# A change to a kernel

A Trainium2 kernel in Tile. Each change is traced through the code before it is run; then its result is given, and at the end why.

## The inputs

From the reference program:

~~~python
D_MODEL = 1024
BATCH = 1
SEQ = 1024
DEPTH = 1
CHUNK = 64
EPS = 1e-6
SSD_EXPAND = 2
SSD_INNER = SSD_EXPAND * D_MODEL
SSD_HEAD_DIM = 64
SSD_HEADS = SSD_INNER // SSD_HEAD_DIM
SSD_GROUPS = 4
SSD_HPG = SSD_HEADS // SSD_GROUPS
SSD_STATE = 128
SSD_CONV = 4
SSD_XBC = SSD_INNER + 2 * SSD_GROUPS * SSD_STATE
SCONV_DIM = D_MODEL
SCONV_K = 3
FFN_HIDDEN = ((8 * D_MODEL + 767) // 768) * 256
IN_SIZES = (SSD_INNER, SSD_XBC, SSD_HEADS, SCONV_DIM, SCONV_DIM, SCONV_DIM, D_MODEL, D_MODEL)
IN_DIM = sum(IN_SIZES)
IN_SPLITS = tuple(int(v) for v in np.cumsum(IN_SIZES)[:-1])
kernel_name = 'hybrid_ssd_shortconv_gated_block'
_drawn_inputs = setup_inputs
def setup_inputs(seed: int = 0) -> dict:
    key = jax.random.key(seed)
    ks = jax.random.split(key, 20)
    f32 = jnp.float32
    def nrm(k, shape, scale):
        return jax.random.normal(k, shape, f32) * scale
    x = jax.random.normal(ks[0], (BATCH, SEQ, D_MODEL), f32)
    dt_init = jnp.exp(jax.random.uniform(ks[5], (DEPTH, SSD_HEADS), f32, np.log(1e-3), np.log(1e-1)))
    dt_bias = dt_init + jnp.log(-jnp.expm1(-dt_init))
    return {
        'x': x,
        'norm_mix_w': 1.0 + nrm(ks[1], (DEPTH, D_MODEL), 0.05),
        'w_in': nrm(ks[2], (DEPTH, D_MODEL, IN_DIM), D_MODEL ** -0.5),
        'ssd_conv_w': nrm(ks[3], (DEPTH, SSD_CONV, SSD_XBC), SSD_CONV ** -0.5),
        'ssd_conv_b': nrm(ks[4], (DEPTH, SSD_XBC), 0.01),
        'dt_bias': dt_bias,
        'a_log': jnp.log(jax.random.uniform(ks[6], (DEPTH, SSD_HEADS), f32, 1.0, 16.0)),
        'd_skip': 1.0 + nrm(ks[7], (DEPTH, SSD_HEADS), 0.1),
        'ssd_norm_w': 1.0 + nrm(ks[8], (DEPTH, SSD_INNER), 0.05),
        'w_ssd_proj': nrm(ks[9], (DEPTH, SSD_INNER, D_MODEL), SSD_INNER ** -0.5),
        'sconv_w': nrm(ks[10], (DEPTH, SCONV_K, SCONV_DIM), SCONV_K ** -0.5),
        'w_sconv_proj': nrm(ks[11], (DEPTH, SCONV_DIM, D_MODEL), SCONV_DIM ** -0.5),
        'w_o': nrm(ks[12], (DEPTH, D_MODEL, D_MODEL), D_MODEL ** -0.5),
        'norm_ffn_w': 1.0 + nrm(ks[13], (DEPTH, D_MODEL), 0.05),
        'w_gate': nrm(ks[14], (DEPTH, D_MODEL, FFN_HIDDEN), D_MODEL ** -0.5),
        'w_up': nrm(ks[15], (DEPTH, D_MODEL, FFN_HIDDEN), D_MODEL ** -0.5),
        'w_down': nrm(ks[16], (DEPTH, FFN_HIDDEN, D_MODEL), FFN_HIDDEN ** -0.5),
        'final_norm_w': 1.0 + nrm(ks[17], (D_MODEL,), 0.05),
    }
def setup_inputs(seed=0):
    import zlib
    import numpy as np
    out = dict(_drawn_inputs(seed))
    spreads = {}
    factors = {'ssd_conv_b': 8.0}
    for name, (base, spread) in spreads.items():
        noise = np.random.default_rng([zlib.crc32(name.encode()), seed]).standard_normal(out[name].shape)
        drawn = base * np.exp(spread * noise) if base else spread * noise
        out[name] = __import__('jax').numpy.asarray(drawn.astype(out[name].dtype))
    for name, factor in factors.items():
        out[name] = (out[name] * factor).astype(out[name].dtype)
    return out
~~~

## The kernel

This version passes the check below. Parts that the changes do not touch are left out, as marked.

~~~python
from contextlib import ExitStack
import concourse.bass as bass
import concourse.tile as tile
from concourse import mybir
from concourse._compat import with_exitstack
from concourse.masks import make_identity, make_upper_triangular
F32 = mybir.dt.float32
F32R = mybir.dt.float32r
AF = mybir.ActivationFunctionType
ALU = mybir.AluOpType
P = 128
S = 1024
D = 1024
KT = D // P
NT = S // P
G = 4
HPG = 8
H = G * HPG
NS = 128
INNER = 2048
XBC0 = INNER
B0 = XBC0 + INNER
# ... lines 23 to 29 left out
FH = 2816
FT = FH // P
EPS = 1e-6
NPAGES = 46
@with_exitstack
def hybrid_block(ctx: ExitStack, tc: tile.TileContext, x, nmw, w_in, cw, cb, dtb, alog, dsk, snw,
                 wssd, scw, wsc, wo, nfw, wg, wu, wd, fnw, out):
    nc = tc.nc
    ET = mybir.EngineType
    ctx.enter_context(tc.manual_schedule(engines={ET.PE, ET.Activation, ET.DVE, ET.Pool, ET.SP}))
    x, w_in, out = x[0], w_in[0], out[0]
    wssd, wsc, wo, wg, wu, wd = wssd[0], wsc[0], wo[0], wg[0], wu[0], wd[0]
    cp = ctx.enter_context(tc.tile_pool(name="cp", bufs=1))
    pp = ctx.enter_context(tc.tile_pool(name="pp", bufs=NPAGES))
    sp = ctx.enter_context(tc.tile_pool(name="sp", bufs=2))
    pj = ctx.enter_context(tc.tile_pool(name="pj", bufs=2, space=bass.MemoryType.PSUM))
    sm = ctx.enter_context(tc.tile_pool(name="sm", bufs=4, space=bass.MemoryType.PSUM))
    dr = ctx.enter_context(tc.tile_pool(name="dr", bufs=1, space=bass.MemoryType.DRAM))
    cnt = [0]
    def nm(s):
        cnt[0] += 1
        return f"{s}_{cnt[0]}"
    def page(s, shape=(P, 1024), dt=F32):
        return pp.tile(list(shape), dt, tag="pg", name=nm(s))
    def bank(s):
        return sm.tile([P, 512], F32, tag="sm", name=nm(s))
    def wide(s):
        return pj.tile([P, 1024], F32, tag="pj", name=nm(s))
    def split(src, s, shape):
        hi = page(s + "h", shape, F32R)
        nc.scalar.activation(hi, src, AF.Copy)
        lo = page(s + "l", shape, F32R)
        nc.vector.tensor_sub(lo, src, hi.bitcast(F32))
        return hi, lo
    def mm3(o, lh, ll, rh, rl, first, last):
        nc.tensor.matmul(o, lh, rh, start=first, stop=False)
        nc.tensor.matmul(o, lh, rl, start=False, stop=False)
        nc.tensor.matmul(o, ll, rh, start=False, stop=last)
    ident = cp.tile([P, P], F32, name="ident")
    make_identity(nc, ident)
    caus = cp.tile([P, P], F32, name="caus")
    make_upper_triangular(nc, caus, val=1.0, diag=True)
    ones = cp.tile([P, 1], F32, name="ones")
    nc.vector.memset(ones, 1.0)
    epst = cp.tile([P, 1], F32, name="epst")
    nc.vector.memset(epst, EPS)
    def rstd_of(ssq, n, s):
        shp = list(ssq.shape)
        v = sp.tile(shp, F32, tag="rv", name=nm(s + "v"))
        nc.vector.tensor_scalar(v, ssq, 1.0 / n, EPS, op0=ALU.mult, op1=ALU.add)
        r = sp.tile(shp, F32, tag="rr", name=nm(s + "r"))
        nc.scalar.activation(r, v, AF.Sqrt)
        nc.vector.reciprocal(r, r)
        q = sp.tile(shp, F32, tag="rq", name=nm(s + "q"))
        nc.vector.tensor_mul(q, r, r)
        nc.vector.tensor_mul(q, q, v)
        nc.vector.tensor_scalar(q, q, -0.5, 1.5, op0=ALU.mult, op1=ALU.add)
        nc.vector.tensor_mul(r, r, q)
        return r
    def rows_sq_on(eng, acc, s):
        src, xn, ssq = acc
        i = len(xn)
        t, r = page(s + "n"), src[i]
        if eng == "v":
            nc.vector.scalar_tensor_tensor(t, r, 1.0, r, op0=ALU.mult, op1=ALU.mult, accum_out=ssq[:, i:i + 1])
        else:
            nc.scalar.activation(t, r, AF.Square, accum_out=ssq[:, i:i + 1])
        xn.append(t)
    def rows_acc(src, s):
        return src, [], sp.tile([P, len(src)], F32, tag="ssq", name=nm(s + "ss"))
    def rows_sq(src, s, engs="aaaa"):
        acc = rows_acc(src, s)
        for e in engs:
            rows_sq_on(e, acc, s)
        return acc
    def rows_scale(src, xn, ssq, act=(), pool=()):
        r = rstd_of(ssq, D, "n")
        for i in range(len(src)):
            if i in pool:
                nc.gpsimd.tensor_scalar(xn[i], src[i], r[:, i:i + 1], 1.0, op0=ALU.mult, op1=ALU.mult)
            elif i in act:
                nc.scalar.activation(xn[i], src[i], AF.Copy, scale=r[:, i:i + 1])
            else:
                nc.vector.tensor_scalar_mul(xn[i], src[i], r[:, i:i + 1])
        return xn
    def to_feature(rows, thi, tlo, half, wcol, nwide=0):
        o = slice(half * 512, half * 512 + 512)
        for k in range(KT):
            if k >= nwide:
                pt = bank("pt")
            else:
                if k % 2 == 0:
                    pw = wide("pt")
                pt = pw[:, (k % 2) * 512:(k % 2) * 512 + 512]
            for i in range(4):
                nc.tensor.transpose(pt[:, i * P:(i + 1) * P], rows[i][:, k * P:(k + 1) * P], ident)
            nc.scalar.activation(thi[k][:, o], pt, AF.Copy, scale=wcol[:, k:k + 1])
            nc.vector.scalar_tensor_tensor(tlo[k][:, o], pt, wcol[:, k:k + 1], thi[k][:, o].bitcast(F32),
                                           op0=ALU.mult, op1=ALU.subtract)
            yield
    class Slab:
        def __init__(self, src, shape, s="w"):
            self.src, self.shape, self.s = src, shape, s
            self.st = self.hl = None
        def load(self):
            if self.st is None:
                self.st = page(self.s + "s", self.shape)
                nc.sync.dma_start(self.st, self.src)
        def split(self):
            if self.hl is None:
                self.load()
                self.hl = split(self.st, self.s, self.shape)
                self.st = None
            return self.hl
    def wslab(w, c0, cols=P, r0=0):
        return Slab(w[r0:r0 + D, c0:c0 + cols].rearrange("(k p) f -> p k f", p=P), (P, KT, cols))
    def wrows(w, r0, n, c0, cols):
        return Slab(w[r0:r0 + n * P, c0:c0 + cols].rearrange("(k p) f -> p k f", p=P), (P, n, cols))
    side = []
    def pump(n=1):
        for _ in range(n):
            while side:
                try:
                    next(side[0])
                    break
                except StopIteration:
                    side.pop(0)
    def drain():
        while side:
            pump()
    LD, LS = 3, 1
    def run(jobs, nxt=()):
        slabs = [j[0] for j in jobs if j[0] is not None] + [j for j in nxt]
        i = -1
        for slab, pe, ev in jobs:
            if slab is None:
                pe()
                continue
            i += 1
            slab.split()
            for k in range(i + 1, min(i + 1 + LS, len(slabs))):
                slabs[k].split()
            for k in range(i + 1, min(i + 1 + LD, len(slabs))):
                slabs[k].load()
            wh, wl = slab.hl
            slab.hl = (None, None)
            ps = pe(wh, wl)
            del wh, wl
            if ev is not None:
                ev(ps)
    def feat_half(ps, wh, wl, act_hi, act_lo, hf, cols=P, ks=range(KT)):
        o = slice(hf * 512, hf * 512 + 512)
        for k in ks:
            mm3(ps[:cols, o], wh[:, k, :], wl[:, k, :], act_hi[k][:, o], act_lo[k][:, o], k == 0, k == KT - 1)
    def feat_pe(act_hi, act_lo):
        def f(wh, wl):
            ps = wide("pr")
            for hf in range(2):
                feat_half(ps, wh, wl, act_hi, act_lo, hf)
                pump()
            return ps
        return f
    def every(gen):
        for _ in gen:
            pass
    def first_two(ja, jb, act_hi, act_lo, cols_a, rows_late, wcol, ready, early=0):
        wa = ja[0].split()
        pa = wide("pr")
        feat_half(pa, *wa, act_hi, act_lo, 0, cols_a)
        wb = jb[0].split()
        rows = ready()
        pb = wide("pr")
        feat_half(pb, *wb, act_hi, act_lo, 0, ks=range(early))
        tf = to_feature(rows, act_hi, act_lo, 1, wcol)
        for k in range(KT):
            next(tf)
            if k >= KT - 4:
                kb = range(early + (k - KT + 4) * (KT - early) // 4, early + (k - KT + 5) * (KT - early) // 4)
                feat_half(pb, *wb, act_hi, act_lo, 0, ks=kb)
        every(tf)
        feat_half(pa, *wa, act_hi, act_lo, 1, cols_a)
        ja[0].hl = None
        for j in rows_late[:2]:
            j[0].load()
        rows_late[0][0].split()
        ja[2](pa)
        feat_half(pb, *wb, act_hi, act_lo, 1)
        jb[0].hl = None
        jb[2](pb)
    xt = [page("x") for _ in range(NT)]
    wdt_s, wb_s = wslab(w_in, DT0, H), wslab(w_in, B0)
    warm = cp.tile([P, 1], F32, name="warm")
# ... lines 222 to 224 left out
    ra = cp.tile([96, P], F32, name="ra")
    nc.sync.dma_start(ra, cw[0].rearrange("k (i p) -> (k i) p", p=P))
    rb = cp.tile([80, P], F32, name="rb")
# ... lines 228 to 236 left out
    d2 = cp.tile([16, 2], F32, name="d2")
    nc.sync.dma_start(d2, dsk.rearrange("o (i j) -> (o i) j", j=2))
    dtbc = cp.tile([H, 1], F32, name="dtbc")
    nc.sync.dma_start(dtbc, dtb.rearrange("o h -> h o"))
    al = cp.tile([H, 1], F32, name="al")
    nc.sync.dma_start(al, alog.rearrange("o h -> h o"))
    rd = cp.tile([16, 2, 64], F32, name="rd")
    cols = cp.tile([P, 192], F32, name="cols")
    cwc = lambda k, i: cols[:, k * 24 + i:k * 24 + i + 1]
    nmc = cols[:, 96:104]
    nfc = cols[:, 104:112]
# ... lines 248 to 251 left out
    ac_d = dr.tile([G, NT, HPG, P], F32, name="ac_d")
    e_d = dr.tile([G, NT, HPG, P], F32, name="e_d")
    y_d = [dr.tile([P, S], F32, name=f"y_d{i}") for i in range(16)]
    v_d = [dr.tile([P, S], F32, name=f"v_d{i}") for i in range(KT)]
    ga_d = [dr.tile([P, S], F32, name=f"ga_d{i}") for i in range(KT)]
    gb_d = [dr.tile([P, S], F32, name=f"gb_d{i}") for i in range(KT)]
    rs_d = [dr.tile([NT, P], F32, name=f"rs_d{i}") for i in range(G)]
    dtt = cp.tile([P, NT, H], F32, name="dtt")
    wdt = cp.tile([P, NT, H], F32, name="wdt")
    nac = cp.tile([P, NT, H], F32, name="nac")
    V = nc.vector
    def time_steps(ps):
        a = cp.tile([H, 1], F32, name="a")
# ... lines 265 to 270 left out
        nc.scalar.activation(e, e, AF.Exp, scale=-1.0)
# ... lines 272 to 275 left out
        nc.gpsimd.memset(ac.rearrange("h (c l) -> h c l", l=P)[:, :, 0:1], 0.0)
        def rest():
            yield
            V.tensor_scalar_add(r, e, 2.0)
# ... lines 280 to 321 left out
    def scan(g, bt, ct, xs, zy):
        hs = slice(g * HPG, (g + 1) * HPG)
        def prep(c):
            ab = page("ab", (P, HPG, P))
            nc.sync.dma_start(ab.rearrange("p h l -> p (h l)"),
                              ac_d[g, c].rearrange("h l -> (h l)").partition_broadcast(P))
            eb = cd = None
            if c > 0:
                eb = sp.tile([P, 4, P], F32, tag="eb", name=nm("eb"))
                for j in range(2):
                    nc.sync.dma_start(eb[64 * j:64 * j + 64, :, :],
                                      e_d[g, c].rearrange("(r j) l -> j r l", j=2)[j].partition_broadcast(64))
            return ab, eb
        def prep2(c, ab):
            cd = None
            if 0 < c < NT - 1:
                cd = sp.tile([P, HPG], F32, tag="cd", name=nm("cd"))
                nc.scalar.activation(cd, ab[:, :, P - 1], AF.Exp)
            for h in range(HPG):
                V.tensor_scalar(ab[:, h, :], ab[:, h, :], nac[:, c, g * HPG + h:g * HPG + h + 1], 0.0,
                                op0=ALU.add, op1=ALU.min)
            nc.scalar.activation(ab, ab, AF.Exp)
            return cd
        state = None
        nxt = prep(0)
        yield
        ncd = prep2(0, nxt[0])
        for c in range(NT):
# ... lines 350 to 364 left out
            if not last:
                V.tensor_mul(xx[:, 1], px3, wdt[:, c, hs].unsqueeze(2).to_broadcast([P, HPG, 64]))
                bh = sp.tile([P, P], F32R, tag="bh", name=nm("bh"))
# ... lines 368 to 372 left out
            cbm = sp.tile([P, P], F32, tag="cbm", name=nm("cbm"))
            V.tensor_mul(cbm, pcb[:, 0:P], caus)
            if not last:
                bl = sp.tile([P, P], F32R, tag="bl", name=nm("bl"))
# ... lines 377 to 379 left out
            if not last:
                ns = sp.tile([P, HPG * 64], F32, tag="st", name=nm("st"))
# ... lines 382 to 386 left out
            t = sp.tile([P, 4, P], F32, tag="t", name=nm("t"))
# ... lines 388 to 401 left out
            if not last:
                if c == 0:
                    nc.scalar.activation(ns, pst, AF.Copy)
                else:
                    V.tensor_add(ns, ns, pst)
                state = ns
# ... lines 408 to 410 left out
            for r in range(4):
                V.scalar_tensor_tensor(t[:, r, :], xs[r][:, cs], dkc(4 * g + r),
                                       t[:, r, :] if c > 0 else pdg[:, r * P:(r + 1) * P],
                                       op0=ALU.mult, op1=ALU.add)
            if not last:
                ncd = prep2(c + 1, nxt[0])
            for r in range(4):
                nc.gpsimd.tensor_mul(zy[r][:, cs], zy[r][:, cs], t[:, r, :])
            yield
        del bt, ct, xs
        yield
        sa = page("sa")
        nc.scalar.activation(sa, zy[0], AF.Square)
        yield
        for r in range(1, 4):
            sb = page("sb")
            nc.scalar.activation(sb, zy[r], AF.Square)
            V.tensor_add(sa, sa, sb)
            del sb
            yield
        yield
        pq = bank("pq")
        for c in range(NT):
            nc.tensor.matmul(pq[:, c:c + 1], sa[:, c * P:(c + 1) * P], ones, start=True, stop=True)
        rs = rstd_of(pq[:, 0:NT], INNER // G, "g")
        yield
        prt = bank("prt")
        nc.tensor.transpose(prt[:NT, :P], rs, ident)
        rst = sp.tile([NT, P], F32, tag="rst", name=nm("rst"))
        nc.scalar.activation(rst, prt[:NT, :P], AF.Copy)
        nc.sync.dma_start(rs_d[g], rst)
        rbc = page("rbc")
        nc.sync.dma_start(rbc, rs_d[g].rearrange("c l -> (c l)").partition_broadcast(P))
        yield
        yield
        for r in range(4):
            V.scalar_tensor_tensor(zy[r], zy[r], snc(4 * g + r), rbc, op0=ALU.mult, op1=ALU.mult)
            nc.sync.dma_start(y_d[4 * g + r], zy[r])
        yield
    def conv_silu(i, out_list):
        def f(ps):
            acc = page("cv")
            nc.scalar.activation(acc, ps, AF.Identity, bias=cbc(i), scale=cwc(3, i))
            for sh in (1, 2, 3):
                V.scalar_tensor_tensor(acc[:, sh:], ps[:, :S - sh], cwc(3 - sh, i), acc[:, sh:],
                                       op0=ALU.mult, op1=ALU.add)
            nc.scalar.activation(acc, acc, AF.Silu)
            out_list.append(acc)
        return f
    def silu_to(out_list):
        def f(ps):
            z = page("z")
            nc.scalar.activation(z, ps, AF.Silu)
            out_list.append(z)
        return f
    def gate_raw(dst):
        def f(ps):
            o = page("gt")
            nc.scalar.activation(o, ps, AF.Copy)
            nc.scalar.dma_start(dst, o)
        return f
    def short_conv(j):
        hold = []
        def f0(ps):
            sc = page("sc")
            nc.scalar.activation(sc, ps, AF.Copy)
            hold.append(sc)
        def f1(ps):
            sc = hold[0]
            V.tensor_mul(sc, ps, sc)
            v = page("v")
            nc.scalar.activation(v, sc, AF.Copy, scale=scc(2, j))
            for sh in (1, 2):
                V.scalar_tensor_tensor(v[:, sh:], sc[:, :S - sh], scc(2 - sh, j), v[:, sh:],
                                       op0=ALU.mult, op1=ALU.add)
            hold[0] = v
        def f2(ps):
            v = hold.pop()
            V.tensor_mul(v, ps, v)
            nc.sync.dma_start(v_d[j], v)
        return f0, f1, f2
    hhi = [page("hh", dt=F32R) for _ in range(KT)]
    hlo = [page("hl", dt=F32R) for _ in range(KT)]
    pe_in = feat_pe(hhi, hlo)
    jobs = [(wdt_s, None, time_steps)]
    filler = []
    for j in range(KT):
        f0, f1, f2 = short_conv(j)
        filler += [(wslab(w_in, SC0 + j * P), pe_in, f0), (wslab(w_in, SX0 + j * P), pe_in, f1),
                   (wslab(w_in, SB0 + j * P), pe_in, f2)]
    for j in range(KT):
        filler += [(wslab(w_in, GA0 + j * P), pe_in, gate_raw(ga_d[j])),
                   (wslab(w_in, GB0 + j * P), pe_in, gate_raw(gb_d[j]))]
    share = [8, 7, 7, 18]
    for g in range(G):
        lst, zs = [], []
        def z_last(ps, g=g, lst=lst, zs=zs):
            silu_to(zs)(ps)
            side.append(scan(g, lst[0], lst[1], lst[2:6], list(zs)))
            if g == G - 1:
                side.append(preload(0, early))
            del lst[:], zs[:]
        cs_ = [B0 + g * P, C0 + g * P] + [XBC0 + (4 * g + r) * P for r in range(4)]
        jobs += [(wb_s if c == B0 else wslab(w_in, c), pe_in, conv_silu((c - XBC0) // P, lst)) for c in cs_]
        zj = [(wslab(w_in, (4 * g + r) * P), pe_in, silu_to(zs) if r < 3 else z_last) for r in range(4)]
        if g == 0:
            for r in range(3):
# ... lines 518 to 523 left out
    def halves(src, q, o, s):
        st = page(s, hs2)
        for i in range(2):
            nc.sync.dma_start(st[:, i, :], src[2 * q + i][:, o])
        return st
    merge = [[], []]
    owed = []
    def settle():
        while owed:
            ms, q = owed.pop()
            ms[q] = split(ms[q], "m", hs2)
    mjobs = [[], []]
    ins = [None, None]
    def merge_jobs(tt):
        o = slice(tt * 512, tt * 512 + 512)
        ms = merge[tt]
        for j in range(KT):
            cur = {}
            def pa(wh, wl, part, cur=cur, j=j):
                if part == 0:
                    cur["ps"] = wide("mg")
                    gt = cur["gt"] = page("gg", hs2)
                    nc.sync.dma_start(gt[:, 0, :], ga_d[j][:, o])
                    nc.sync.dma_start(gt[:, 1, :], gb_d[j][:, o])
                if part == 2:
                    settle()
                    nc.scalar.activation(cur["gt"], cur["gt"], AF.Sigmoid)
                ys, vs = ins[tt]
                ps = cur["ps"]
                for k in range(8):
                    if part < 2:
                        q = part * 4 + k // 2
                        mm3(ps[:, 0:512], wh[:, k, :], wl[:, k, :], ys[q][0][:, k % 2, :], ys[q][1][:, k % 2, :],
                            part == 0 and k == 0, part == 1 and k == 7)
                    else:
                        mm3(ps[:, 512:1024], wh[:, k, :], wl[:, k, :], vs[k // 2][0][:, k % 2, :],
                            vs[k // 2][1][:, k % 2, :], k == 0, k == 7)
                    if k % 4 == 3:
                        pump()
            def ev(_, cur=cur, j=j):
                gt = cur["gt"]
                gf = gt.rearrange("p a l -> p (a l)")
                V.tensor_mul(gf, cur["ps"], gf)
                if j % 2 == 0:
                    ms.append(page("mf", hs2))
                V.tensor_add(ms[-1][:, j % 2, :], gt[:, 0, :], gt[:, 1, :])
                if j % 2 == 1:
                    owed.append((ms, j // 2))
                cur.clear()
                if j == KT - 1:
                    settle()
                    ins[tt] = None
            mjobs[tt] += [(wslab(wssd, j * P), lambda h, l, f=pa: f(h, l, 0), None),
                          (wslab(wsc, j * P), lambda h, l, f=pa: f(h, l, 2), None),
                          (wslab(wssd, j * P, r0=D), lambda h, l, f=pa: f(h, l, 1), ev)]
    merge_jobs(0)
    merge_jobs(1)
    h1 = [None] * NT
    ojobs = [[], []]
    sq1h = {}
    def out_jobs(tt):
        for n in range(2):
            no = slice(n * 512, n * 512 + 512)
            cur = {}
            for q in range(4):
                def pe(wh, wl, q=q, n=n, no=no, cur=cur):
                    if q == 0:
                        cur["pb"] = [bank("po") for _ in range(4)]
                        if n == 0:
                            for i in range(4 * tt, 4 * tt + 4):
                                h1[i] = page("h1")
                                nc.sync.dma_start(h1[i], x[i * P:(i + 1) * P, :])
                    pump()
                    mh, ml = merge[tt][q]
                    for kk in range(2):
                        for i in range(4):
                            io = slice(i * P, (i + 1) * P)
                            mm3(cur["pb"][i], mh[:, kk, io], ml[:, kk, io], wh[:, kk, :], wl[:, kk, :],
                                q == 0 and kk == 0, q == 3 and kk == 1)
                    if n == 1:
                        merge[tt][q] = None
                def ev(_, n=n, no=no, cur=cur):
                    for i in range(4):
                        V.tensor_add(h1[4 * tt + i][:, no], h1[4 * tt + i][:, no], cur["pb"][i])
                    cur.clear()
                    if tt == 1:
                        if n == 0:
                            sq1h["n"] = [page("hn") for _ in range(4)]
                            sq1h["s"] = cp.tile([P, 2, 4], F32, name="ssq1")
                        for i in range(4):
                            t, r, ac = sq1h["n"][i][:, no], h1[4 + i][:, no], sq1h["s"][:, n, i:i + 1]
                            if i % 2:
                                V.scalar_tensor_tensor(t, r, 1.0, r, op0=ALU.mult, op1=ALU.mult, accum_out=ac)
                            else:
                                nc.scalar.activation(t, r, AF.Square, accum_out=ac)
                ojobs[tt].append((wrows(wo, q * 256, 2, n * 512, 512), pe, ev if q == 3 else None))
    out_jobs(0)
    out_jobs(1)
    def preload(tt, parts):
        o = slice(tt * 512, tt * 512 + 512)
        if ins[tt] is None:
            ins[tt] = ([None] * 8, [None] * 4)
        ahead = None
        for p in list(parts) + [None]:
            st = p and halves((y_d, v_d)[p[0]], p[1], o, "yv"[p[0]])
            if ahead is not None:
                (kind, q), t = ahead
                ins[tt][kind][q] = split(t, "yv"[kind], hs2)
                del t
            ahead = p and (p, st)
            del st
            yield
    early = [(0, 0), (0, 1), (0, 2), (0, 3), (1, 0), (1, 1), (1, 2), (1, 3)]
    late = [(0, 4), (0, 5), (0, 6), (0, 7)]
    a0 = rows_sq(xt[0:4], "x", "avav")
    a1 = rows_acc(xt[4:8], "x")
    del xt
    pc = bank("pc")
    nc.tensor.transpose(pc[:, 0:96], ra, ident[:96, :96])
    nc.tensor.transpose(pc[:, 96:176], rb, ident[:80, :80])
    nc.vector.tensor_copy(cols[:, 0:176], pc[:, 0:176])
    r0 = rows_scale(*a0, act=(2,), pool=(3,))
    rows_sq_on("a", a1, "x")
    rows_sq_on("v", a1, "x")
    wdt_s.split()
    tf = to_feature(r0, hhi, hlo, 0, nmc)
    for _ in range(2):
        next(tf)
    rows_sq_on("a", a1, "x")
    rows_sq_on("v", a1, "x")
    for _ in range(4):
        next(tf)
    r1 = rows_scale(*a1, pool=(0, 1, 2))
    every(tf)
    del a0, r0, tf
    nc.vector.tensor_copy(rd, d2.unsqueeze(2).to_broadcast([16, 2, 64]))
    first_two(jobs[0], jobs[1], hhi, hlo, H, jobs[2:5], nmc, lambda: r1, early=3)
    del a1, r1
    pd2 = bank("pd2")
    nc.tensor.transpose(pd2[:, 0:16], rd.rearrange("a b c -> a (b c)"), ident[:16, :16])
    nc.vector.tensor_copy(cols[:, 176:192], pd2[:, 0:16])
    run(jobs[2:], [mjobs[0][i][0] for i in range(3)])
    drain()
    side.append(preload(0, late))
    pump(1)
    run(mjobs[0], [ojobs[0][i][0] for i in range(3)])
    side.append(preload(1, early))
    run(ojobs[0], [mjobs[1][i][0] for i in range(3)])
    drain()
    side.append(preload(1, late))
    pump(1)
    def norm0():
        for _ in range(6):
            yield
        norm0_rows.append(rows_sq(h1[0:4], "h"))
        yield
        norm0_rows[0] = rows_scale(*norm0_rows[0])
        yield
    norm0_rows = []
    side.append(norm0())
    run(mjobs[1], [ojobs[1][i][0] for i in range(3)])
    drain()
    h2hi = [page("gh", dt=F32R) for _ in range(KT)]
    h2lo = [page("gl", dt=F32R) for _ in range(KT)]
    side.append(to_feature(norm0_rows.pop(), h2hi, h2lo, 0, nfc, nwide=KT))
    fb = page("fb")
    nc.sync.dma_start(fb, fnw.partition_broadcast(P))
    fjobs = []
    pe_ff = feat_pe(h2hi, h2lo)
    chunks = [3] * 6 + [4]
    def ffn(chunk_i, f0, cn):
        us, wds, gu = [], [], []
        lastc = f0 + cn == FT
        for f in range(f0, f0 + cn):
            cur = {}
            wds_f = Slab(wd[f * P:(f + 1) * P, :], (P, D), "d")
            def ev_g(ps, cur=cur, wds_f=wds_f):
                wds_f.load()
                cur["sg"] = page("sg")
                nc.scalar.activation(cur["sg"], ps, AF.Silu)
            def ev_u(ps, cur=cur, wds_f=wds_f):
                sg = cur.pop("sg")
                V.tensor_mul(sg, ps, sg)
                if lastc:
                    wds.append(wds_f.split())
                us.append(split(sg, "fu", (P, S)))
                if not lastc:
                    wds.append(wds_f.split())
            gu += [(wslab(wg, f * P), pe_ff, ev_g), (wslab(wu, f * P), pe_ff, ev_u)]
        def finish(i, o, ssq):
            on_act = i == NT - 1
            if on_act:
                hf = page("hf", (P, 512))
                V.tensor_mul(hf, h1[i][:, 512:], fb[:, 512:])
            V.tensor_add(ssq[:, 0:1], ssq[:, 0:1], ssq[:, 1:2])
            r = rstd_of(ssq[:, 0:1], D, "f")
            for n in range(2):
                no = slice(n * 512, n * 512 + 512)
                if on_act and n == 1:
                    nc.scalar.activation(o[:, no], hf, AF.Copy, scale=r)
                else:
                    V.scalar_tensor_tensor(o[:, no], h1[i][:, no], r, fb[:, no], op0=ALU.mult, op1=ALU.mult)
                nc.sync.dma_start(out[i * P:(i + 1) * P, no], o[:, no])
        def pe_d():
            for i in range(NT):
                io = slice(i * P, (i + 1) * P)
                if lastc:
                    o, ssq = page("fo"), sp.tile([P, 2], F32, tag="fss", name=nm("fss"))
                pbs = [bank("pd"), bank("pd")]
                held = cn - 1 if lastc and i == 0 else cn
                for n, kk in [(n, k) for n in range(2) for k in range(held)] + \
                             [(n, k) for n in range(2) for k in range(held, cn)]:
                    no = slice(n * 512, n * 512 + 512)
                    mm3(pbs[n], us[kk][0][:, io], us[kk][1][:, io], wds[kk][0][:, no], wds[kk][1][:, no],
                        kk == 0, kk == cn - 1)
                for n in range(2):
                    no = slice(n * 512, n * 512 + 512)
                    pb = pbs[n]
                    V.tensor_add(h1[i][:, no], h1[i][:, no], pb)
                    if lastc:
                        nc.scalar.activation(o[:, no], h1[i][:, no], AF.Square, accum_out=ssq[:, n:n + 1])
                if lastc:
                    finish(i, o, ssq)
            us.clear()
            wds.clear()
        return gu, (None, pe_d, None)
    f0, prev = 0, None
    for ci, cn in enumerate(chunks):
        gu, dn = ffn(ci, f0, cn)
        fjobs += (gu[:1] + [prev] + gu[1:]) if ci else gu
        prev = dn
        f0 += cn
    fjobs.append(prev)
    def first_slabs():
        for j in fjobs[:2]:
            j[0].split()
            yield
    def late_rows():
        s2 = sq1h["s"]
        V.tensor_add(s2[:, 0, :], s2[:, 0, :], s2[:, 1, :])
        return rows_scale(h1[4:8], sq1h.pop("n"), s2[:, 0, :], act=(3,))
    side.append(first_slabs())
    run(ojobs[1], [fjobs[i][0] for i in range(2)])
    drain()
    first_two(fjobs[0], fjobs[1], h2hi, h2lo, P, fjobs[2:5], nfc, late_rows, early=3)
    run(fjobs[2:])
_INS = ['x', 'norm_mix_w', 'w_in', 'ssd_conv_w', 'ssd_conv_b', 'dt_bias', 'a_log', 'd_skip', 'ssd_norm_w',
        'w_ssd_proj', 'sconv_w', 'w_sconv_proj', 'w_o', 'norm_ffn_w', 'w_gate', 'w_up', 'w_down', 'final_norm_w']
_OUTS = [((1, 1024, 1024), 'float32')]
def kernel(**inputs):
    import numpy as _np
    import concourse.bacc as _bacc
    import concourse.tile as _tile
    from concourse import mybir as _mybir
    from concourse.bass_utils import run_bass_kernel_spmd as _run
    nc = _bacc.Bacc("TRN2", target_bir_lowering=False, num_devices=1)
    arrays, args = {}, []
    for name in _INS:
        a = _np.ascontiguousarray(inputs[name])
        arrays[f"in_{name}_dram"] = a
        args.append(nc.dram_tensor(f"in_{name}_dram", a.shape, _mybir.dt.from_np(a.dtype), kind="ExternalInput").ap())
    for i, (shape, dtype) in enumerate(_OUTS):
        dt = _mybir.dt.from_np(_np.dtype(dtype))
        args.append(nc.dram_tensor(f"out_{i}_dram", shape, dt, kind="ExternalOutput").ap())
    with _tile.TileContext(nc) as tc:
        hybrid_block(tc, *args)
    r = _run(nc, [arrays], core_ids=[0])
    return r.results[0]["out_0_dram"]
~~~

## The check

Each version is built for the chip and then run in the instruction-level simulator with its race detector on. The run must end, and the outputs must be finite and agree with the reference within bounds. A version can fail by a data race, a semaphore race, a deadlock, NaN or inf, wrong values, a read of memory that it has not written, or a refusal by the build. The simulator fills memory that was never written with NaN and refuses most reads of bytes that still belong to an earlier tile. Tile gives a tile its slot at its first write; tiles of one tag take their slots in the order in which the code first writes them, while other ready work may be reordered; a deadlock over slots is found when the kernel is built.

## Change 1, to the kernel above

~~~diff
--- before.py
+++ after.py
@@ -635,6 +635,295 @@
             yield
     early = [(0, 0), (0, 1), (0, 2), (0, 3), (1, 0), (1, 1), (1, 2), (1, 3)]
     late = [(0, 4), (0, 5), (0, 6), (0, 7)]
+    FU = FT // 2
+    HB = (P, 2, 512)
+    h1_d = [dr.tile([P, D], F32, name=f"h1_d{i}") for i in range(NT)]
+    u_d = [dr.tile([P, FU, 512], F32, name=f"u_d{i}") for i in range(7)]
+    U_AT = {"A11": 0, "A12": 1, "A22": 2, "S1": 3, "S2": 4, "S3": 5, "S4": 6}
+    A_OF = {1: "A11", 2: "A12", 3: "S4", 4: "A22", 5: "S1", 6: "S2", 7: "S3"}
+    B_OF = {1: "B11", 2: "B21", 3: "B22", 4: "T4", 5: "T1", 6: "T2", 7: "T3"}
+    ORDER = (1, 2, 6, 5, 7, 3, 4)
+    LAST = (1, 2, 6, 5, 3, 7, 4)
+    def mmc(o, lh, ll, rh, rl, first, last):
+        nc.tensor.matmul(o, lh, rh, start=first, stop=False, skip_group_check=True)
+        nc.tensor.matmul(o, lh, rl, start=False, stop=False, skip_group_check=True)
+        nc.tensor.matmul(o, ll, rh, start=False, stop=last, skip_group_check=True)
+    def ffn_phase(rows0):
+        T = {}
+        def fill(rows, raw, half):
+            for k in range(KT):
+                if k % 2 == 0:
+                    pg = page("br", HB)
+                    raw[k // 4].append(pg)
+                pt = bank("pt")
+                for i in range(4):
+                    nc.tensor.transpose(pt[:, i * P:(i + 1) * P], rows[i][:, k * P:(k + 1) * P], ident)
+                if k % 2 == 0:
+                    nc.scalar.activation(pg[:, k % 2, :], pt, AF.Copy, scale=nfc[:, k:k + 1])
+                else:
+                    V.tensor_scalar_mul(pg[:, k % 2, :], pt, nfc[:, k:k + 1])
+                yield
+        def put(name, pages):
+            T[name] = []
+            for pg in pages:
+                T[name].append(split(pg, "t", HB))
+                yield
+        raw0, raw1 = ([], []), ([], [])
+        def first_half():
+            yield from fill(rows0, raw0, 0)
+            yield from put("B11", raw0[0])
+            yield from put("B21", raw0[1])
+        def second_half(rows):
+            yield from fill(rows, raw1, 1)
+            t1 = [page("t1", HB) for _ in range(2)]
+            for k in range(2):
+                V.tensor_sub(t1[k], raw1[0][k], raw0[0][k])
+            t2 = [page("t2", HB) for _ in range(2)]
+            for k in range(2):
+                V.tensor_sub(t2[k], raw1[1][k], t1[k])
+            raw0[0].clear()
+            yield from put("T2", t2)
+            yield from put("T1", t1)
+            for k in range(2):
+                V.tensor_sub(raw1[0][k], raw1[1][k], raw1[0][k])
+            yield from put("T3", raw1[0])
+            yield from put("B22", raw1[1])
+            for k in range(2):
+                V.tensor_sub(raw0[1][k], raw0[1][k], t2[k])
+            yield from put("T4", raw0[1])
+        def unit(u):
+            raw, opd, cur = {}, {}, {}
+            def load(i, l):
+                t = raw[f"A{i}{l}"] = page("ws", (P, 4, 2, P))
+                f = (u + (i - 1) * FU) * P
+                for j, w in enumerate((wg, wu)):
+                    nc.sync.dma_start(t[:, :, j, :], w[(l - 1) * 512:l * 512, f:f + P].rearrange("(k p) f -> p k f", p=P))
+            def prep(n):
+                if n == 6:
+                    e = raw["S1"] = page("se", (P, 4, 2, P))
+                    V.tensor_add(e, raw["A21"], raw["A22"])
+                    V.tensor_sub(raw["A21"], raw["A11"], raw["A21"])
+                    V.tensor_sub(raw["A11"], e, raw["A11"])
+                    raw["S3"], raw["S2"] = raw.pop("A21"), raw.pop("A11")
+                if n == 3:
+                    raw["S4"] = raw.pop("A12")
+                    V.tensor_sub(raw["S4"], raw["S4"], raw.pop("S2"))
+                opd[n] = split(raw[A_OF[n]], "w", (P, 4, 2, P))
+                if n in (5, 7, 3, 4):
+                    raw.pop(A_OF[n])
+            def pe(n):
+                h, l = opd.pop(n)
+                if n == 1:
+                    cur["b"] = wide("fb")
+                if n in (2, 5):
+                    cur["d"] = [bank("fd") for _ in range(2)]
+                for m in range(2):
+                    o = cur["b"][:, m * 512:m * 512 + 512] if n in (1, 6, 7, 4) else cur["d"][m]
+                    for k in range(4):
+                        th, tl = T[B_OF[n]][k // 2]
+                        mmc(o, h[:, k, m, :], l[:, k, m, :], th[:, k % 2, :], tl[:, k % 2, :],
+                            k == 0 and n in (1, 2, 5), k == 3 and n in (2, 3, 4))
+            def gated(c, out):
+                nc.scalar.activation(c[:, 0, :], c[:, 0, :], AF.Silu)
+                V.tensor_mul(out, c[:, 0, :], c[:, 1, :])
+            def ev(n):
+                b, d = cur.get("b"), cur.get("d")
+                if n == 1:
+                    cur["c11"] = page("c", HB)
+                    nc.scalar.activation(cur["c11"].rearrange("p a l -> p (a l)"), b, AF.Copy)
+                elif n == 2:
+                    cur["ua"], cur["ub"] = page("ua", HB), page("ub", HB)
+                    c = cur.pop("c11")
+                    for m in range(2):
+                        V.tensor_add(c[:, m, :], c[:, m, :], d[m])
+                    gated(c, cur["ua"][:, 0, :])
+                elif n == 6:
+                    cur["c12"] = page("c", HB)
+                    nc.scalar.activation(cur["c12"].rearrange("p a l -> p (a l)"), b, AF.Copy)
+                elif n == 5:
+                    c = cur["c22"] = page("c", HB)
+                    for m in range(2):
+                        nc.scalar.activation(c[:, m, :], d[m], AF.Copy)
+                elif n == 7:
+                    c = cur.pop("c22")
+                    cf = c.rearrange("p a l -> p (a l)")
+                    V.tensor_add(cf, cf, b)
+                    gated(c, cur["ub"][:, 0, :])
+                elif n == 3:
+                    c = cur.pop("c12")
+                    for m in range(2):
+                        V.tensor_add(c[:, m, :], c[:, m, :], d[m])
+                    gated(c, cur["ua"][:, 1, :])
+                else:
+                    g = page("sg", (P, 512))
+                    nc.scalar.activation(g, b[:, 0:512], AF.Silu)
+                    V.tensor_mul(cur["ub"][:, 1, :], b[:, 512:1024], g)
+                    us, ut = page("us", HB), page("ut", HB)
+                    a11, a21, a22, a12 = cur["ua"][:, 0, :], cur["ua"][:, 1, :], cur["ub"][:, 0, :], cur["ub"][:, 1, :]
+                    s1, s2, s3, s4 = us[:, 0, :], us[:, 1, :], ut[:, 0, :], ut[:, 1, :]
+                    nc.gpsimd.tensor_add(s1, a21, a22)
+                    nc.gpsimd.tensor_sub(s2, s1, a11)
+                    nc.gpsimd.tensor_sub(s3, a11, a21)
+                    nc.gpsimd.tensor_sub(s4, a12, s2)
+                    for name, t in (("A11", a11), ("A12", a12), ("A22", a22), ("S1", s1), ("S2", s2), ("S3", s3),
+                                    ("S4", s4)):
+                        nc.sync.dma_start(u_d[U_AT[name]][:, u, :], t)
+                    cur.clear()
+            return [(lambda n=n: prep(n), lambda n=n: pe(n), lambda n=n: ev(n)) for n in ORDER], load
+        units = [unit(u) for u in range(FU)]
+        steps = [s for st, _ in units for s in st]
+        loads = [(u, il) for u in range(FU) for il in ((1, 1), (1, 2), (2, 1), (2, 2))]
+        done = [0]
+        def load_to(n):
+            while done[0] < min(n, len(loads)):
+                u, il = loads[done[0]]
+                units[u][1](*il)
+                done[0] += 1
+        side.append(first_half())
+        def early_weights():
+            for i in range(2):
+                load_to(4 * i + 2)
+                steps[7 * i][0]()
+                yield
+                steps[7 * i + 1][0]()
+                yield
+            load_to(4)
+            yield
+        side.append(early_weights())
+        run(ojobs[1], [])
+        drain()
+        s2 = sq1h["s"]
+        V.tensor_add(s2[:, 0, :], s2[:, 0, :], s2[:, 1, :])
+        rows1 = rows_scale(h1[4:8], sq1h.pop("n"), s2[:, 0, :], act=(3,))
+        for i in range(NT):
+            nc.sync.dma_start(h1_d[i], h1[i])
+            h1[i] = None
+        gen = second_half(rows1)
+        for s in (0, 1, 7):
+            steps[s][1]()
+            steps[s][2]()
+        for _ in range(KT + 4):
+            next(gen, None)
+        steps[8][1]()
+        steps[8][2]()
+        side.append(gen)
+        rest = steps[2:7] + steps[9:]
+        rest[0][0]()
+        for i, (_, pe, ev) in enumerate(rest):
+            pump(3)
+            load_to(8 + (i + 4) * 4 // 7)
+            pe()
+            ev()
+            if i + 1 < len(rest) and i < 1:
+                rest[i + 1][0]()
+            if i + 2 < len(rest):
+                rest[i + 2][0]()
+        drain()
+        fb = page("fb")
+        nc.sync.dma_start(fb, fnw.partition_broadcast(P))
+        for i in range(NT):
+            h1[i] = page("h1")
+            nc.sync.dma_start(h1[i], h1_d[i])
+        stretches = [(0, 4), (4, 4), (8, 3)]
+        def down(u0, nu, order):
+            raw, opd, cur = {}, {}, {}
+            parts = [(k, min(2, nu - k)) for k in range(0, nu, 2)]
+            def load_b(l, j):
+                raw[f"B{l}{j}"] = []
+                for k, n in parts:
+                    t = page("ds", (P, n, 512))
+                    r = ((l - 1) * FU + u0 + k) * P
+                    nc.sync.dma_start(t, wd[r:r + n * P, (j - 1) * 512:j * 512].rearrange("(k p) d -> p k d", p=P))
+                    raw[f"B{l}{j}"].append(t)
+            def load_a(n):
+                raw[A_OF[n]] = []
+                for k, w in parts:
+                    t = page("uo", (P, w, 512))
+                    nc.sync.dma_start(t, u_d[U_AT[A_OF[n]]][:, u0 + k:u0 + k + w, :])
+                    raw[A_OF[n]].append(t)
+            def prep(n):
+                load_a(n)
+                yield
+                for k, w in parts:
+                    i = k // 2
+                    if n == 6:
+                        t1, t2 = page("t1", (P, w, 512)), page("t2", (P, w, 512))
+                        raw.setdefault("T1", []).append(t1)
+                        raw.setdefault("T2", []).append(t2)
+                        V.tensor_sub(t1, raw["B12"][i], raw["B11"][i])
+                        V.tensor_sub(t2, raw["B22"][i], t1)
+                        yield
+                    if n == 7:
+                        V.tensor_sub(raw["B12"][i], raw["B22"][i], raw["B12"][i])
+                        raw.setdefault("T3", []).append(raw["B12"][i])
+                    if n == 4:
+                        V.tensor_sub(raw["B21"][i], raw["B21"][i], raw["T2"][i])
+                        raw.setdefault("T4", []).append(raw["B21"][i])
+                    a = split(raw[A_OF[n]][i], "u", (P, w, 512))
+                    yield
+                    b = split(raw[B_OF[n]][i], "d", (P, w, 512))
+                    opd.setdefault(n, []).append((a, b))
+                    yield
+            def pe(n, m):
+                if n == 1 and m == 0:
+                    cur["b"] = []
+                if n in (2, 5) and m == 0:
+                    cur["d"] = []
+                if n == 1:
+                    if m % 2 == 0:
+                        cur["w"] = wide("db")
+                    cur["b"].append(cur["w"][:, (m % 2) * 512:(m % 2) * 512 + 512])
+                if n in (2, 5):
+                    cur["d"].append(bank("dd"))
+                o = (cur["b"] if n in (1, 6, 7, 4) else cur["d"])[m]
+                mo = slice(m * P, (m + 1) * P)
+                for k in range(nu):
+                    (ah, al), (bh, bl) = opd[n][k // 2]
+                    mmc(o, ah[:, k % 2, mo], al[:, k % 2, mo], bh[:, k % 2, :], bl[:, k % 2, :],
+                        k == 0 and n in (1, 2, 5), k == nu - 1 and n in (2, 3, 4))
+                if m == 3:
+                    opd.pop(n)
+            TO = {1: (0, 0), 2: (0, 0), 6: (0, 1), 5: (1, 1), 7: (1, 1), 3: (0, 1), 4: (1, 0)}
+            def ev(n, m):
+                i, j = TO[n]
+                o = (cur["b"] if n in (1, 6, 7, 4) else cur["d"])[m]
+                r = h1[4 * i + m][:, j * 512:j * 512 + 512]
+                V.tensor_add(r, r, o)
+            return order, load_b, prep, pe, ev
+        dn = [down(u0, nu, ORDER if u0 + nu < FU else LAST) for u0, nu in stretches]
+        seq = [(s, n) for s in range(len(dn)) for n in dn[s][0]]
+        BL = ((1, 1), (2, 1), (1, 2), (2, 2))
+        need = {1: 1, 2: 2, 6: 4}
+        loaded = [0] * len(dn)
+        def loads_for(s, n):
+            while loaded[s] < need.get(n, 0):
+                dn[s][1](*BL[loaded[s]])
+                loaded[s] += 1
+        def prep_of(s, n):
+            loads_for(s, n)
+            yield from dn[s][2](n)
+        def finish(i):
+            o, ssq = page("fo"), sp.tile([P, 2], F32, tag="fss", name=nm("fss"))
+            for n in range(2):
+                no = slice(n * 512, n * 512 + 512)
+                nc.scalar.activation(o[:, no], h1[i][:, no], AF.Square, accum_out=ssq[:, n:n + 1])
+            V.tensor_add(ssq[:, 0:1], ssq[:, 0:1], ssq[:, 1:2])
+            r = rstd_of(ssq[:, 0:1], D, "f")
+            for n in range(2):
+                no = slice(n * 512, n * 512 + 512)
+                V.scalar_tensor_tensor(o[:, no], h1[i][:, no], r, fb[:, no], op0=ALU.mult, op1=ALU.mult)
+                nc.sync.dma_start(out[i * P:(i + 1) * P, no], o[:, no])
+        every(prep_of(*seq[0]))
+        for q, (s, n) in enumerate(seq):
+            nxt = prep_of(*seq[q + 1]) if q + 1 < len(seq) else iter(())
+            for m in range(4):
+                dn[s][3](n, m)
+                dn[s][4](n, m)
+                for _ in range(3):
+                    next(nxt, None)
+                if s == len(dn) - 1 and n in (3, 4):
+                    finish(m if n == 3 else 4 + m)
+            every(nxt)
     a0 = rows_sq(xt[0:4], "x", "avav")
     a1 = rows_acc(xt[4:8], "x")
     del xt
@@ -683,90 +972,7 @@
     side.append(norm0())
     run(mjobs[1], [ojobs[1][i][0] for i in range(3)])
     drain()
-    h2hi = [page("gh", dt=F32R) for _ in range(KT)]
-    h2lo = [page("gl", dt=F32R) for _ in range(KT)]
-    side.append(to_feature(norm0_rows.pop(), h2hi, h2lo, 0, nfc, nwide=KT))
-    fb = page("fb")
-    nc.sync.dma_start(fb, fnw.partition_broadcast(P))
-    fjobs = []
-    pe_ff = feat_pe(h2hi, h2lo)
-    chunks = [3] * 6 + [4]
-    def ffn(chunk_i, f0, cn):
-        us, wds, gu = [], [], []
-        lastc = f0 + cn == FT
-        for f in range(f0, f0 + cn):
-            cur = {}
-            wds_f = Slab(wd[f * P:(f + 1) * P, :], (P, D), "d")
-            def ev_g(ps, cur=cur, wds_f=wds_f):
-                wds_f.load()
-                cur["sg"] = page("sg")
-                nc.scalar.activation(cur["sg"], ps, AF.Silu)
-            def ev_u(ps, cur=cur, wds_f=wds_f):
-                sg = cur.pop("sg")
-                V.tensor_mul(sg, ps, sg)
-                if lastc:
-                    wds.append(wds_f.split())
-                us.append(split(sg, "fu", (P, S)))
-                if not lastc:
-                    wds.append(wds_f.split())
-            gu += [(wslab(wg, f * P), pe_ff, ev_g), (wslab(wu, f * P), pe_ff, ev_u)]
-        def finish(i, o, ssq):
-            on_act = i == NT - 1
-            if on_act:
-                hf = page("hf", (P, 512))
-                V.tensor_mul(hf, h1[i][:, 512:], fb[:, 512:])
-            V.tensor_add(ssq[:, 0:1], ssq[:, 0:1], ssq[:, 1:2])
-            r = rstd_of(ssq[:, 0:1], D, "f")
-            for n in range(2):
-                no = slice(n * 512, n * 512 + 512)
-                if on_act and n == 1:
-                    nc.scalar.activation(o[:, no], hf, AF.Copy, scale=r)
-                else:
-                    V.scalar_tensor_tensor(o[:, no], h1[i][:, no], r, fb[:, no], op0=ALU.mult, op1=ALU.mult)
-                nc.sync.dma_start(out[i * P:(i + 1) * P, no], o[:, no])
-        def pe_d():
-            for i in range(NT):
-                io = slice(i * P, (i + 1) * P)
-                if lastc:
-                    o, ssq = page("fo"), sp.tile([P, 2], F32, tag="fss", name=nm("fss"))
-                pbs = [bank("pd"), bank("pd")]
-                held = cn - 1 if lastc and i == 0 else cn
-                for n, kk in [(n, k) for n in range(2) for k in range(held)] + \
-                             [(n, k) for n in range(2) for k in range(held, cn)]:
-                    no = slice(n * 512, n * 512 + 512)
-                    mm3(pbs[n], us[kk][0][:, io], us[kk][1][:, io], wds[kk][0][:, no], wds[kk][1][:, no],
-                        kk == 0, kk == cn - 1)
-                for n in range(2):
-                    no = slice(n * 512, n * 512 + 512)
-                    pb = pbs[n]
-                    V.tensor_add(h1[i][:, no], h1[i][:, no], pb)
-                    if lastc:
-                        nc.scalar.activation(o[:, no], h1[i][:, no], AF.Square, accum_out=ssq[:, n:n + 1])
-                if lastc:
-                    finish(i, o, ssq)
-            us.clear()
-            wds.clear()
-        return gu, (None, pe_d, None)
-    f0, prev = 0, None
-    for ci, cn in enumerate(chunks):
-        gu, dn = ffn(ci, f0, cn)
-        fjobs += (gu[:1] + [prev] + gu[1:]) if ci else gu
-        prev = dn
-        f0 += cn
-    fjobs.append(prev)
-    def first_slabs():
-        for j in fjobs[:2]:
-            j[0].split()
-            yield
-    def late_rows():
-        s2 = sq1h["s"]
-        V.tensor_add(s2[:, 0, :], s2[:, 0, :], s2[:, 1, :])
-        return rows_scale(h1[4:8], sq1h.pop("n"), s2[:, 0, :], act=(3,))
-    side.append(first_slabs())
-    run(ojobs[1], [fjobs[i][0] for i in range(2)])
-    drain()
-    first_two(fjobs[0], fjobs[1], h2hi, h2lo, P, fjobs[2:5], nfc, late_rows, early=3)
-    run(fjobs[2:])
+    ffn_phase(norm0_rows.pop())
 _INS = ['x', 'norm_mix_w', 'w_in', 'ssd_conv_w', 'ssd_conv_b', 'dt_bias', 'a_log', 'd_skip', 'ssd_norm_w',
         'w_ssd_proj', 'sconv_w', 'w_sconv_proj', 'w_o', 'norm_ffn_w', 'w_gate', 'w_up', 'w_down', 'final_norm_w']
 _OUTS = [((1, 1024, 1024), 'float32')]
~~~

### Trace

1. The diff, hunk by hunk.
- Constants: `FU = 11`, DRAM tiles `h1_d` (8) and `u_d` (7), the operand tables and two orders.
- `mmc`: `mm3` with `skip_group_check=True`.
- `ffn_phase`, token part: `fill` uses tag `pg` pages and tag `sm` banks; `put` splits into F32R pages; `first_half` and `second_half` build seven token operands.
- `unit`: weights to pages, `wide` tiles (tag `pj`), two `sm` banks, stores to `u_d`.
- Driver: side generators, `run(ojobs[1], [])`, the h1 spill to `h1_d`, 77 steps.
- `down`: three stretches over `wd`, two `wide` tiles, four `sm` banks, then `finish`.
- Tail: the old FFN goes, with its `to_feature(..., nwide=KT)` and `first_two` calls; `ffn_phase(norm0_rows.pop())` replaces it.

2. Is the algebra right? T1=B12-B11, T2=B22-T1, T3=B22-B12, and T4=B21-T2, negated from the usual form. S1=A21+A22, S2=S1-A11, S3=A11-A21, S4=A12-S2. Bank `b` accumulates products 1, 6, 7, 4; `d` holds product 2, then 5 and 3. So C11=P1+P2, C12=(P1+P6)+(P5+P3), C22=P5+(P1+P6+P7), C21=P1+P6+P7+P4 with the sign carried by T4. `ev` copies `b` at 1 and 6, and `d` at 5, at the right moments. The values agree.

3. Are the accumulation flags sound? `k == 0 and n in (1, 2, 5)` starts each bank once, and each `m` has its own 2 KiB bank, so no start clears another open group. The Trainium skill's PSUM page allows a synchronised read of a partial sum mid-group, and Tile orders each read against the next write. This closes.

4. Do the halves match? `fill` puts k=0..3 in `raw[0]` and 4..7 in `raw[1]`, two k per page; `pe` reads `T[...][k // 2]` at `k % 2`. `load` takes rows `(l-1)*512` and column tile `u+(i-1)*11`; u=10, i=2 gives tile 21, the last of 22. In the U matrix `a21` is `ua[:, 1]` (tokens 512 up, tile u) and `a12` is `ub[:, 1]` (tokens 0 up, tile u+11). These fit the second product, whose A is tokens by features.

5. Is every operand made before use? `early_weights` loads 2 then 6 tiles and preps steps 0, 1, 7, 8. Twelve `next(gen)` calls are 8 fills, two T2 pages and two T1 pages. Step i=0 splits T3 and B22's first page; i=1 splits B22's second and T4's two. Product 7 runs at i=2, 3 at i=3, 4 at i=4. A unit u>=2 preps n=6 at i=10+7(u-2), with 4u+8 loads requested and 4u+4 needed. Nothing is read early.

6. Do 46 pages suffice in the units? Before `rest[0][0]()`: T operands 16, raw token pages 8, weights 6, `ua` 2, total 32. The i=0 prep gives 35, three pumps leave 38, four loads 42, the product and `c12` 41, preps 43 with a peak of 44. At i=1 the peak is 45, on B22's second split and again on T4's second. At unit 0's n=4, `us` and `ut` bring 45. The later units stay lower. It fits, narrowly.

7. Does `down` hold? h1 8, `fb` 1, B raw 8, T1 and T2 4, operands of two products 16, A raw 2: 39. In `LAST` rows 0 to 3 are complete at n=3 and rows 4 to 7 at n=4, matching `finish(m if n == 3 else 4 + m)`. Four `dd` banks at n=5 follow the drained four of n=2. This closes.

8. Does the `sm` tag, 4 slots, hold while `ojobs[1]` runs? `side.append(first_half())` precedes `run(ojobs[1], [])`, so each `pe` in `out_jobs` pumps `fill`. `fill` takes `pt = bank("pt")` for every k; the removed call had `nwide=KT`, which put all eight transposes in tag `pj` instead.
- q=0: `cur["pb"]` is made, unwritten. The pump writes `pt` for k=0, and its evacuation lets it go. Then `mm3` first-writes four `po` tiles: all 4 slots taken.
- q=1: `pump()` comes before the matmuls. Fill k=1 calls `nc.tensor.transpose(pt[...]...)`, the first write of a fifth `sm` tile.
- The four `po` tiles are released only after `ev`, attached by `ev if q == 3 else None`. It reads `cur["pb"][i]` after the matmuls of q=1, 2, 3, which stand behind this transpose in the PE stream.

9. Could anything free a slot earlier? Older `pc` and `pd2` are long done, so they neither help nor hurt; the free count is exactly zero. Could the q=1 matmuls pass the blocked transpose? The kernel opens with `tc.manual_schedule(engines={ET.PE, ...})`, naming PE, so the written PE order is what is to be kept. Then the transpose waits for a `po` release, the release waits for `V.tensor_add`, and that waits for matmuls behind the transpose: a cycle. Only a reordering of PE work past the stalled transpose would break it, and the printed lines do not promise one.

10. Weighing. The algebra, page counts, flags and later bank use close. The finding is the fifth `sm` tile at q=1 of `ojobs[1]`, n=0, met while slots are assigned at build and before any value exists. The forecast is a deadlock over PSUM slots. The left-out scan lines play no part, since the side list is drained before this point.

Verdict before the run: it deadlocks (chance of passing: 9 in 100).

### Result

The version deadlocked.

~~~text
DeadlockException: Deadlock detected!
Tile pt_1425_9843 (needed by I-9844, InstMatmult from kernel.py::660) is waiting for a slot of tag 'sm' of pool 'sm' (bufs=4); all of that tag's slots are held by po_1411_9792, po_1412_9793, po_1413_9794, po_1414_9795.
If the tiles on a line above must be live at the same time, raise bufs= for their tag or give some of them another tag.
  line 994, in kernel: with _tile.TileContext(nc) as tc:
~~~

## Trying a fix

Step 8 found it: `pt_1425_9843`, written by the transpose I-9844, is the fifth `sm` tile beside `po_1411_9792` to `po_1414_9795`, against `bufs=4`. The first half needs the idle `pj` slots; the second half must keep `sm`, since two `fb` tiles then hold `pj`.

~~~diff
--- before.py
+++ after.py
@@ -656,5 +656,10 @@
                     pg = page("br", HB)
                     raw[k // 4].append(pg)
-                pt = bank("pt")
+                    if half == 0:
+                        pw = wide("pt")
+                if half == 0:
+                    pt = pw[:, (k % 2) * 512:(k % 2) * 512 + 512]
+                else:
+                    pt = bank("pt")
                 for i in range(4):
                     nc.tensor.transpose(pt[:, i * P:(i + 1) * P], rows[i][:, k * P:(k + 1) * P], ident)
~~~

During `run(ojobs[1], [])` the `po` tiles alone use `sm`, and `fill` rotates through two `pj` tiles that no output job needs. Its eight pumps match the eight fills. In the second half, two `fd` tiles at most meet one `pt` tile. Pages recount to a peak of 45 of 46. The remaining risk is that narrow count, or a fault in the new accumulation groups or stores that the deadlock hid. Chance of passing: 77 in 100.

The patched version passed the check.

The run confirms that the patched version builds, finishes and gives right values in the simulator; it was not run on a chip. The patch cures the fault. It writes no wait of its own and gives up no part of the change: only the first half's eight PSUM outputs move, two to a `wide` tile. Where the try says that `fill` rotates through two `pj` tiles, two slots are meant: the first half makes four `wide` tiles. The second half keeps `bank("pt")` soundly. No other printed place shows the slip. The run does not measure the page peak of 45.

## Why change 1 failed

The rule comes from the code and the check's slot rules: under a kept engine order, a tile may be first written only where its tag has a free slot, or one whose release needs nothing that stands behind the write in that order. Here the releasing `V.tensor_add` needed matmuls that stood behind the write.

Before the change, `nwide=KT` protected these pumped transposes: it put them in tag `pj`, which `out_jobs` does not use, so the four `po` banks could stay live across all four jobs of an n.

On a chip. The build stops while the instructions are being ordered, so no program exists and nothing reaches a chip.

The trace in hindsight. Steps 8 and 9 decided it.

One wording is false. Step 8 says `nwide=KT` "put all eight transposes in tag `pj`"; there are eight k with four transposes each, 32 in all, in four wide tiles. One count in step 6 is one too high: at unit 0's n=4, "`us` and `ut` bring 45" holds only if `sg` is still counted; by last use it is 44. Neither touches the verdict.

Two other page totals recount: 32 before `rest[0][0]()` and a peak of 45 of 46 at i=1. They suppose that a page is freed at its last use, which no printed line fixes. On that footing the 39 of step 7 is an upper bound, not a peak: it counts all of `B11` beside all of `T1`, although making `T1` is the last use of `B11`, and both raw A pages beside the operands split from them. The patched version settles that the pages suffice and that the algebra holds in the simulator.

Step 9 left open whether PE work could be reordered past the stalled transpose; the message settles that it was not.

To carry over. When a side generator is pumped inside jobs that hold tiles across several calls, count at each pump the tiles of a tag whose release needs work behind the pump, and the generator's new one, against `bufs`. When a call with a tag-choosing argument such as `nwide=KT` is replaced, check which tag the new code writes.
